# A change to a kernel

A Trainium2 kernel in Tile for eight cores. Each change is traced through the code before it is run; then its result is given, and at the end why.

## The inputs

From the reference program:

~~~python
D_MODEL = 1024
BATCH = 1
SEQ = 1024
DEPTH = 2
ROPE_THETA = 10000.0
QBLOCK = 128
NORM_EPS = 1e-6
NEG_INF = -1e30
MLA_HEADS = 8
MLA_Q_LORA = 384
MLA_KV_LORA = 256
MLA_NOPE = 64
MLA_ROPE = 32
MLA_V = 64
SWA_HEADS = 8
SWA_KV_HEADS = 2
SWA_HD = 64
SWA_WINDOW = 128
DIFF_HEADS = 4
DIFF_HD = 64
FOX_HEADS = 8
FOX_HD = 64
FORGET_BIAS_MEAN = 3.0
EVEN_WIDTH = MLA_HEADS * MLA_V + SWA_HEADS * SWA_HD
ODD_WIDTH = DIFF_HEADS * 2 * DIFF_HD + FOX_HEADS * FOX_HD
EVEN_SPLITS = [MLA_Q_LORA, MLA_KV_LORA, MLA_ROPE, SWA_HEADS * SWA_HD,
               SWA_KV_HEADS * SWA_HD, SWA_KV_HEADS * SWA_HD, EVEN_WIDTH]
ODD_SPLITS = [DIFF_HEADS * 2 * DIFF_HD, DIFF_HEADS * 2 * DIFF_HD, DIFF_HEADS * 2 * DIFF_HD,
              FOX_HEADS * FOX_HD, FOX_HEADS * FOX_HD, FOX_HEADS * FOX_HD, FOX_HEADS, ODD_WIDTH]
EVEN_IN = sum(EVEN_SPLITS)
ODD_IN = sum(ODD_SPLITS)
kernel_name = 'hybrid_mla_swa_diff_fox_block'
_drawn_inputs = setup_float32
def setup_float32(seed: int = 0) -> dict:
    key = jax.random.key(0)
    ks = jax.random.split(key, 20)
    n_even = (DEPTH + 1) // 2
    n_odd = DEPTH // 2
    def nrm(k, shape, std):
        return std * jax.random.normal(k, shape, jnp.float32)
    return {
        'x': nrm(ks[0], (BATCH, SEQ, D_MODEL), 1.0),
        'c': nrm(ks[1], (BATCH, D_MODEL), 1.0),
        'w_ada': nrm(ks[2], (DEPTH, D_MODEL, 3 * D_MODEL), 0.5 * D_MODEL ** -0.5),
        'b_ada': nrm(ks[3], (DEPTH, 3 * D_MODEL), 0.01),
        'g_pre': 1.0 + nrm(ks[4], (DEPTH, D_MODEL), 0.02),
        'g_post': 1.0 + nrm(ks[5], (DEPTH, D_MODEL), 0.02),
        'ev_w_in': nrm(ks[6], (n_even, D_MODEL, EVEN_IN), D_MODEL ** -0.5),
        'ev_q_norm': 1.0 + nrm(ks[7], (n_even, MLA_Q_LORA), 0.02),
        'ev_kv_norm': 1.0 + nrm(ks[8], (n_even, MLA_KV_LORA), 0.02),
        'ev_w_uq': nrm(ks[9], (n_even, MLA_Q_LORA, MLA_HEADS * (MLA_NOPE + MLA_ROPE)), MLA_Q_LORA ** -0.5),
        'ev_w_ukv': nrm(ks[10], (n_even, MLA_KV_LORA, MLA_HEADS * (MLA_NOPE + MLA_V)), MLA_KV_LORA ** -0.5),
        'ev_sinks': nrm(ks[11], (n_even, SWA_HEADS), 0.5),
        'ev_w_out': nrm(ks[12], (n_even, EVEN_WIDTH, D_MODEL), EVEN_WIDTH ** -0.5),
        'od_w_in': nrm(ks[13], (n_odd, D_MODEL, ODD_IN), D_MODEL ** -0.5),
        'od_forget_bias': FORGET_BIAS_MEAN + nrm(ks[14], (n_odd, FOX_HEADS), 0.5),
        'od_lambda': nrm(ks[15], (n_odd, 4, DIFF_HD), 0.1),
        'od_subln': 1.0 + nrm(ks[16], (n_odd, 2 * DIFF_HD), 0.02),
        'od_w_out': nrm(ks[17], (n_odd, ODD_WIDTH, D_MODEL), ODD_WIDTH ** -0.5),
    }
def setup_float32(seed=0):
    import zlib
    import numpy as np
    out = dict(_drawn_inputs(seed))
    spreads = {}
    factors = {'b_ada': 3.006,
     'g_pre': 5.278,
     'g_post': 6.526,
     'ev_q_norm': 8.0,
     'ev_kv_norm': 8.0,
     'ev_sinks': 8.0,
     'od_subln': 8.0}
    for name, (base, spread) in spreads.items():
        noise = np.random.default_rng([zlib.crc32(name.encode()), seed]).standard_normal(out[name].shape)
        drawn = base * np.exp(spread * noise) if base else spread * noise
        out[name] = __import__('jax').numpy.asarray(drawn.astype(out[name].dtype))
    for name, factor in factors.items():
        out[name] = (out[name] * factor).astype(out[name].dtype)
    return out
def setup_inputs():
    return {k: jnp.asarray(v).astype(jnp.bfloat16) for k, v in setup_float32(0).items()}
~~~

## The kernel

This version passes the check below. Parts that the changes do not touch are left out, as marked.

~~~python
import math
import numpy as np
import ml_dtypes
from concourse import mybir
import concourse.bass as bass
from concourse.replica_groups import get_cc_xor_peer_info
BF = mybir.dt.bfloat16
F16 = mybir.dt.float16
F32 = mybir.dt.float32
AX = mybir.AxisListType
ALU = mybir.AluOpType
ACTF = mybir.ActivationFunctionType
# ... lines 13 to 15 left out
EPS = 1e-6
# ... lines 17 to 29 left out
def _tables():
# ... lines 31 to 33 left out
    trig = np.concatenate([c64, s64, c64 * 0.125, s64 * 0.125, c32, s32, c32 * sc, s32 * sc], 1).astype(np.float32)
# ... lines 35 to 38 left out
    cb = np.concatenate([np.eye(128, dtype=np.float32), prv, own, prv.T, own.T], 1).astype(ml_dtypes.bfloat16)
    ident = np.eye(128, dtype=np.float16)
    upper = np.triu(np.ones((128, 128), np.float16))
    return trig, cb, ident, upper
HOP = 0.2
class Plan:
# ... lines 45 to 53 left out
    def add(self, eng, dur, fn, deps=(), use=(), at=0.0, bias=0.0):
        t = Plan.Task()
        t.eng, t.dur, t.fn, t.at, t.bias = eng, dur, fn, at, bias
        t.base = self.base
        t.deps = [d for d in deps if d is not None]
        t.use, t.start, t.end, t.succ = list(use), None, None, []
        t.n = len(self.tasks)
        for h in t.use:
            h.users.append(t)
        for d in t.deps:
            d.succ.append(t)
        self.tasks.append(t)
        return t
    def run(self):
        for t in reversed(self.tasks):
            t.prio = t.dur + max([u.prio + (HOP if u.eng != t.eng else 0.02) for u in t.succ] + [t.bias])
        for t in self.tasks:
            t.prio += t.base
        left, free, pools = list(self.tasks), {}, {k: [0.0] * n for k, n in self.caps.items()}
        while left:
            best = []
            for t in left:
                if any(d.end is None for d in t.deps):
                    continue
                est = max([t.at, free.get(t.eng, 0.0)] + [d.end + (HOP if d.eng != t.eng else 0.02) for d in t.deps])
# ... lines 79 to 86 left out
                best.append((est, t))
            if not best:
                raise RuntimeError("plan is stuck: " + str([(t.eng, t.n, [u.kind for u in t.use]) for t in left if all(d.end is not None for d in t.deps)]) + str({k: len(v) for k, v in pools.items()}))
# ... lines 90 to 93 left out
            for h in t.use:
                if not h.held:
                    h.held = True
                    pools[h.kind].sort()
                    pools[h.kind].pop(0)
                if all(u.end is not None for u in h.users):
                    pools[h.kind].append(max(u.end for u in h.users) + HOP)
# ... lines 101 to 103 left out
        for t in order:
            if t.eng == "PE":
# ... lines 106 to 111 left out
        for t in order:
            print("P %6.2f %s%s %s %.2f %.2f" % (t.start, " " * (12 * ["PE", "DVE", "ACT", "POOL", "LINK"].index(t.eng)), t.eng, getattr(t.fn, "__qualname__", "-").replace("kernel.<locals>.", "").replace("<locals>.", ""), t.dur, t.prio))
        print("PLAN", max(t.end for t in self.tasks))
def kernel(tc, ins, outs):
    nc = tc.nc
    V, A, G, T, S = nc.vector, nc.scalar, nc.gpsimd, nc.tensor, nc.sync
    trig_np, cb_np, ident_np, upper_np = _tables()
    trig_d = nc.inline_tensor(trig_np)
    cb_d = nc.inline_tensor(cb_np)
# ... lines 121 to 123 left out
    pid = nc.sync.partition_id()
    with tc.sbuf_pool(name="per", bufs=1) as per, tc.sbuf_pool(name="wk", bufs=2) as wk, \
            tc.psum_pool(name="ps", bufs=7) as psP, tc.psum_pool(name="psW", bufs=1) as psW, \
            nc.allow_low_precision(reason="fp16 operands"), \
            tc.manual_schedule():
        def P(shape, dt, name, tag=None):
            return per.tile(shape, dt, name=name, tag=tag or name)
        def W(shape, dt, tag, bufs=None):
            return wk.tile(shape, dt, tag=tag, name=tag, **({} if bufs is None else {"bufs": bufs}))
# ... lines 133 to 140 left out
        rF = P([128, 8, 324], F16, "rF")
        oM = P([128, 8, 64], F16, "oM")
        oS = P([128, 8, 64], F16, "oS")
        oD = P([128, 8, 128], F16, "oD")
        oF = P([128, 8, 64], F16, "oF")
        xall = P([128, 8, 1024], BF, "xall")
        cw = P([8, 128], BF, "cw")
        S.dma_start(out=cw[:], in_=ins["c"].rearrange("b (k p) -> (b k) p", p=128))
        id8 = P([8, 8], BF, "id8")
        A.dma_start(out=id8[:], in_=id8_d[:])
        wada0 = P([128, 8, 384], BF, "wada0", "wada")
        S.dma_start(out=wada0[:], in_=ins["w_ada"][0].rearrange("(k p) n -> p k n", p=128))
        bv = P([6, 128], BF, "bv")
        G.dma_start(out=bv[:], in_=ins["b_ada"].rearrange("l (k p) -> (l k) p", p=128))
        cb = P([128, 640], BF, "cb")
# ... lines 156 to 174 stand in the diff
        w0g = P([128, 8, 1024], BF, "w0g", "T3")
        wo0 = P([128, 8, 1024], BF, "wo0", "T4")
        wo0d = ins["ev_w_out"][0].rearrange("(k p) n -> p k n", p=128)
        w1d = ins["od_w_in"][0].rearrange("(k p) n -> p k n", p=128)
        w1qk = P([128, 8, 1024], BF, "w1qk")
        wff = P([128, 8, 8], BF, "wff")
        w1f = xall
        nsk = P([128, 1], F32, "nsk")
        sinkb = P([128, 1], BF, "sinkb")
        sinkf = P([128, 1], F32, "sinkf")
        fbias = P([128, 8], BF, "fbias")
        lamp = P([128, 256], BF, "lamp")
        subln = P([128, 128], BF, "subln")
        upper = P([128, 128], F16, "upper")
        warm = P([1, 1], F32, "warm")
        V.memset(warm[:], 0.0)
        A.activation(warm[:], warm[:], ACTF.Exp)
        mhalf = P([128, 8], F32, "mhalf")
        G.memset(mhalf[:], -0.5)
        sM = P([128, 8, 322], F16, "sM", "SA")
        sS = P([128, 8, 322], F16, "sS", "SB")
        wz = P([128, 512], BF, "wz")
        V.memset(wz[:], 0.0)
        V.memset(rM[96:128, :, 0:256], 0.0)
        V.memset(rM[96:97, :, 128:256], 1.0)
        G.memset(sM[:, :, 320:322], 1.0)
        G.memset(sS[:, :, 320:322], 1.0)
        def rsqrt(ss, n, tag):
            width = ss[0].shape[1]
            r = W([128, width], F32, tag)
            t = W([128, width], F32, tag + "t")
            if len(ss) == 2:
                V.scalar_tensor_tensor(t[:], ss[0], n * EPS, ss[1], op0=ALU.add, op1=ALU.add)
            else:
                V.tensor_scalar(t[:], ss[0], n * EPS, None, op0=ALU.add)
            G.tensor_tensor(r[:], t[:], mhalf[:, 0:width], op=ALU.pow)
            return r
# ... lines 212 to 218 stand in the diff
            def after(load, trigger):
                tc.add_manual_dep(load.ins, trigger.ins.name,
                                  mybir.DependencyInfo(mybir.DependencyClass.Sync, mybir.DependencyReason.DATA),
                                  reason="exchange before bulk load")
            wps = psW.tile([128, 512], F32, name="wps", tag="w")
            def warm_pe(n):
                for _ in range(n):
                    T.matmul(wps[:], wz[:, 0:128], wz[:], start=True, stop=True)
            def a2a(dst, src, parts=None):
                sem = sems.pop(0)
                inc = 0
                for p, a, b in parts or [(128, 0, dst.shape[2])]:
                    inc += cc.remote_dma_broadcast_einops(dst[0:p, :, a:b], src[0:p, :, a:b], remote_sem=sem,
                                                          rearrange="R p S f -> S p R f")
                cc.wait_inc(sem, inc, acquire=[dst[:]])
            def allgather(dst, src):
                sem = sems.pop(0)
                inc = cc.remote_dma_broadcast_einops(dst[:], src[:], remote_sem=sem, repeat="R p f -> S p R f")
                cc.wait_inc(sem, inc, acquire=[dst[:]])
            warm_pe(4)
            cps = pO([128, 8], BF)
# ... lines 240 to 243 left out
            A.activation(th[:], cz[:], ACTF.Tanh, scale=0.5)
            sc32 = W([128, 8], F32, "sc32")
            V.scalar_tensor_tensor(sc32[:], th[:], 1.0, cz[:], op0=ALU.add, op1=ALU.mult)
            cond = P([128, 8, 2], F16, "cond")
            V.tensor_scalar(cond[:, :, 0], sc32[:], 0.5, None, op0=ALU.mult)
            V.scalar_tensor_tensor(cond[:, :, 1], sc32[:], 0.5, cond[:, :, 0], op0=ALU.mult, op1=ALU.subtract)
            bcol = P([128, 6], F32, "bcol")
            gcol = P([128, 32], F32, "gcol")
            def ada_mm(wa, ps):
                for c in range(3):
                    for k in range(8):
                        T.matmul(ps[:, c, :], wa[:, k, c * 128:(c + 1) * 128], cond[:, k, :],
                                 start=(k == 0), stop=(k == 7))
            def ada_send(l, dst, ps):
                m = P([128, 3], F32, f"modme{l}")
                tmp = W([128, 3], F32, "adat")
                V.tensor_tensor(tmp[:], ps[:, :, 0], bcol[:, 3 * l:3 + 3 * l], op=ALU.add)
                last = V.tensor_tensor(m[:], ps[:, :, 1], tmp[:], op=ALU.add)
                allgather(dst, m)
                return last
# ... lines 264 to 278 stand in the diff
            S.dma_start(out=fbias[:], in_=ins["od_forget_bias"][0:1, :].broadcast_to([128, 8]))
# ... lines 280 to 296 stand in the diff
            V.scalar_tensor_tensor(dl[:], id32[:], r0[:], dh[:], op0=ALU.mult, op1=ALU.subtract)
            xT = [pT([128, 4, 128]) for _ in range(2)]
            for k in range(8):
                T.matmul(xT[k // 4][:, k % 4, :], xo[:, k * 128:(k + 1) * 128], dh[:], start=True, stop=False)
                T.matmul(xT[k // 4][:, k % 4, :], xo[:, k * 128:(k + 1) * 128], dl[:], start=False, stop=True)
            trig16 = P([128, 256], F16, "trig16")
            G.tensor_copy(trig16[:], trig[:, 0:256])
            latf = W([128, 640], F32, "yg", bufs=1)
            G.tensor_scalar(latf[:, 0:384], latn[:, 0:384], 384 ** 0.5, None, op0=ALU.mult)
            G.tensor_scalar(latf[:, 384:640], latn[:, 384:640], 16.0, None, op0=ALU.mult)
            G.memset(rS[64:128, :, 0:256], 0.0)
            G.memset(rS[64:65, :, 128:256], 1.0)
            def modulated(l, src, mod):
                modf = mod[:].rearrange("p r c -> p (r c)")
                a = P([128, 8], F32, f"a{l}")
                V.scalar_tensor_tensor(a[:], modf[:, 8:16], 1.0, gcol[:, 8 * l:8 + 8 * l], op0=ALU.add, op1=ALU.mult)
                h = P([128, 8, 128], F16, f"h{l}", "HT")
                for n in range(4):
                    V.tensor_scalar(h[:, n, :], src[0][:, n, :], a[:, n:n + 1], modf[:, n:n + 1], op0=ALU.mult, op1=ALU.add)
                    k = 4 + n
                    A.activation(h[:, k, :], src[1][:, n, :], ACTF.Identity, scale=a[:, k:k + 1], bias=modf[:, k:k + 1])
# ... lines 318 to 326 left out
            def rope(out, src, H, D, cos, sin, tag):
                h2 = D // 2
                t1 = W([128, H, D], F32, "r1" + tag, bufs=1)
                t2 = W([128, H, D], F32, "r2" + tag, bufs=1)
                V.tensor_tensor(t2[:, :, 0:h2], src[:, :, h2:D], sin[:, 0:h2].unsqueeze(1).broadcast_to([128, H, h2]), op=ALU.mult)
                V.tensor_tensor(t2[:, :, h2:D], src[:, :, 0:h2], sin[:, h2:D].unsqueeze(1).broadcast_to([128, H, h2]), op=ALU.mult)
                V.tensor_tensor(t1[:], src, cos.unsqueeze(1).broadcast_to([128, H, D]), op=ALU.mult)
                V.tensor_tensor(out, t1[:], t2[:], op=ALU.add)
            def rope16(out, src, H, cos, sin, tag):
                z = W([128, H, 64], F16, "rz" + tag, bufs=2)
                A.activation(z[:], src, ACTF.Identity)
                def rotate():
                    t1 = W([128, H, 64], F16, "r1" + tag, bufs=1)
                    t2 = W([128, H, 64], F16, "r2" + tag, bufs=1)
                    V.tensor_tensor(t2[:, :, 0:32], z[:, :, 32:64], sin[:, 0:32].unsqueeze(1).broadcast_to([128, H, 32]), op=ALU.mult)
                    V.tensor_tensor(t2[:, :, 32:64], z[:, :, 0:32], sin[:, 32:64].unsqueeze(1).broadcast_to([128, H, 32]), op=ALU.mult)
                    V.tensor_tensor(t1[:], z[:], cos.unsqueeze(1).broadcast_to([128, H, 64]), op=ALU.mult)
# ... lines 344 to 346 left out
            c32, s32, cq32, sq32 = (trig[:, 256 + i * 32:288 + i * 32] for i in range(4))
            zc = pS([128, 384])
            proj(zc[:], h0, w0, 0, 384, KO)
            zk = pS([128, 288])
            proj(zk[:], h0, w0, 384, 672, KO)
            ssl = W([128, 2], F32, "ssl")
            jkl = W([128, 384], BF, "junkl", bufs=1)
            A.activation(jkl[:, 0:384], zc[:], ACTF.Square, accum_out=ssl[:, 0:1])
            rq = rsqrt([ssl[:, 0:1]], 384, "rq")
            A.activation(jkl[:, 0:256], zk[:, 0:256], ACTF.Square, accum_out=ssl[:, 1:2])
            lat = W([128, 640], F16, "lat", bufs=1)
            V.scalar_tensor_tensor(lat[:, 0:384], zc[:], rq[:], latf[:, 0:384], op0=ALU.mult, op1=ALU.mult)
            rkv = rsqrt([ssl[:, 1:2]], 256, "rkv")
            krr = W([128, 1, 32], F16, "krr")
            rope(krr[:], zk[:, 256:288].rearrange("p (h d) -> p h d", h=1), 1, 32, c32, s32, "k32")
            V.scalar_tensor_tensor(lat[:, 384:640], zk[:, 0:256], rkv[:], latf[:, 384:640], op0=ALU.mult, op1=ALU.mult)
# ... lines 363 to 366 left out
            A.activation(latT[:, 0:3, :], tq[:], ACTF.Identity)
            krp = pO([128, 128])
            T.matmul(krp[64:96, :], krr[:, 0, :], ident[:], start=True, stop=True)
            krT = W([96, 128], F16, "krT", bufs=1)
            V.tensor_copy(krT[64:96, :], krp[64:96, :])
            G.tensor_copy(sM[64:96, :, 128:256], krT[64:96, :].unsqueeze(1).broadcast_to([32, 8, 128]))
# ... lines 373 to 375 left out
            A.activation(latT[:, 3:5, :], tkv[:], ACTF.Identity)
# ... lines 377 to 386 left out
            A.activation(qt[:, :, 0:64], uqn[:], ACTF.Copy, scale=96 ** -0.5)
            kTp = [pS([64, 4, 128]) for _ in range(2)]
# ... lines 389 to 393 left out
            A.activation(sM[0:64, 0:4, 128:256], kTp[0][:], ACTF.Identity)
# ... lines 395 to 398 left out
            A.activation(sM[:, :, 256:320], uv[:], ACTF.Identity)
            V.tensor_copy(sM[0:64, 4:8, 128:256], kTp[1][:])
            for g in range(2):
# ... lines 402 to 405 left out
                if g == 0:
                    m_ready = A.activation(dst, qtp[0:96], ACTF.Identity)
# ... lines 408 to 410 left out
            after(S.dma_start(out=w0g[:, :, 0:512], in_=w0d[:, :, 1440:1952]), m_ready)
            S.dma_start(out=w0g[:, :, 512:1024], in_=w0d[:, :, 1952:2464])
            V.tensor_scalar(nsk[:], sinkb[:], -1.0, None, op0=ALU.mult)
            V.tensor_copy(sinkf[:], sinkb[:])
            zrq = W([128, 8, 64], F16, "zr", bufs=2)
            zrk = W([128, 2, 64], F16, "zrk", bufs=1)
            def tiled(pieces):
                tiles = []
                for p in sorted(pieces, key=lambda p: -len(p[2])):
                    for t in tiles:
                        if sum(len(q[2]) for q in t) + len(p[2]) <= 4:
                            t.append(p)
                            break
                    else:
                        tiles.append([p])
                return tiles
            class Att:
# ... lines 428 to 433 left out
                def scores(self, pl, blocks, deps):
                    i0, m = blocks[0], len(blocks)
                    wide = not self.window and len(self.keys(blocks[-1])) > 4
                    red = W([128, 4], F32, "red", bufs=10)
                    pieces = []
                    for i in blocks:
                        js = self.keys(i)
                        for b in range(0, len(js), 4):
                            pieces.append((i, b // 4, js[b:b + 4]))
                    done = []
                    def one(tile):
                        h, h2, bx = pl.slot("ps"), pl.slot("s"), {}
                        def mm():
                            bx["t"] = t = pS([128, 512])
                            o, todo = 0, []
                            for i, c, js in tile:
# ... lines 450 to 453 left out
                                if diag:
                                    mw = 256 if self.window and len(js) == 2 else 128
                                    T.matmul(t[:, o + w - mw:o + w], identB, cb[:, 384 - mw:384], start=False, stop=True)
                                todo.append((i - i0 + c * m, o, w, 1))
# ... lines 458 to 467 left out
                        a = pl.add("PE", 0.066 * nk + 0.07 * len(tile), mm, deps, [h, h2])
                        done.append(pl.add("DVE", 0.135 * nk + 0.07 * len(tile), rd, [a], [h, h2]))
                    for tile in tiled(pieces):
                        one(tile)
                    if self.window:
                        return pl.add("DVE", 0.07, lambda: V.tensor_tensor(self.qaug[:, i0:i0 + m, 0], red[:, 0:m], nsk[:].broadcast_to([128, m]), op=ALU.min), done)
# ... lines 474 to 476 left out
                def row(self, pl, blocks, dep):
# ... lines 478 to 483 left out
                    def ev():
                        A.activation(self.r[a:b, i0:i0 + m, 0:128], bx["t"][a:b, 0:m * 128].rearrange("p (m q) -> p m q", m=m), ACTF.Identity)
                    def se():
                        self.se[i0] = W([128, 4], F32, "se", bufs=2)
                        A.activation(self.se[i0][:, 0:m], self.qaug[:, i0:i0 + m, 0], ACTF.Exp, bias=sinkf[:])
                    t = pl.add("PE", 0.07 * m, mm, [dep], [h])
# ... lines 490 to 492 left out
                def st(self, pl, blocks, dep):
                    ks = [(i, j) for i in blocks for j in self.keys(i)]
                    done = []
                    def one(part):
                        h, h2, hp, bx = pl.slot("ps"), pl.slot("t"), pl.slot("pe"), {}
                        def mm():
                            bx["t"] = t = pS([128, 4, 128])
                            for n, (i, j) in enumerate(part):
                                mask = 512 if j == i else 384 if self.window else None
                                T.matmul(t[:, n, :], self.r[:, j, 128:256], self.r[:, i, 0:128], start=True, stop=mask is None)
                                if mask is not None:
                                    T.matmul(t[:, n, :], identB, cb[:, mask:mask + 128], start=False, stop=True)
                        def ex():
                            p = W([128, 4, 128], BF, "pe", bufs=7)
                            A.activation(p[:, 0:len(part), :], bx["t"][:, 0:len(part), :], ACTF.Exp)
# ... lines 508 to 510 left out
                        t = pl.add("PE", 0.066 * (len(part) + masks), mm, [dep], [h, h2, hp])
                        done.append((set(part), hp, pl.add("ACT", 0.06 + 0.105 * len(part), ex, [t], [h, h2, hp])))
# ... lines 513 to 515 left out
                def pv(self, pl, blocks, done):
# ... lines 517 to 527 left out
                    def ev():
                        op = bx["op"]
                        den = op[:, :, dv]
                        if self.window:
                            d = W([128, 4], F32, "den", bufs=4)
                            V.tensor_tensor(d[:, 0:m], den, self.se[i0][:, 0:m], op=ALU.add)
                            den = d[:, 0:m]
                        rec = W([128, 4], F32, "rec", bufs=8)
                        V.reciprocal(rec[:, 0:m], den)
                        V.tensor_tensor(self.emit[:, i0:i0 + m, :], op[:, :, 0:dv],
                                        rec[:, 0:m].unsqueeze(2).broadcast_to([128, m, dv]), op=ALU.mult)
                    t = pl.add("PE", len(ks) * (0.034 if dv < 100 else 0.066), mm, [d[2] for d in mine], [h] + [d[1] for d in mine])
                    return pl.add("DVE", 0.2 + (0.2 if self.window else 0.0) + 0.00105 * m * dv, ev, [t, self.sdep if self.window else None], [h])
                def build(self, pl, groups, deps, step, base=0.0):
                    outs_ = []
                    for n, g in enumerate(groups):
                        pl.base = base + 2.0 * (len(groups) - 1 - n)
                        ex = self.st(pl, g, self.row(pl, g, self.scores(pl, g, deps)))
                        for b in range(0, len(g), step):
                            outs_.append(self.pv(pl, g[b:b + step], ex))
                    pl.base = 0.0
                    return outs_
            def group_T(pl, blocks, emits, deps):
# ... lines 551 to 555 left out
                t = pl.add("PE", 0.066 * len(blocks), mm, deps, [h])
                return [pl.add(e, d, lambda f=f: f(bx["t"]), [t], [h]) for e, d, f in emits]
            def project(pl, lhs, w, a, b, deps, at=0.0, parts=4, order=None, shape=None, bias=0.0):
# ... lines 559 to 567 left out
                for p in range(parts):
                    t = pl.add("PE", max(0.000514 * (b - a), 0.03) * per_, lambda p=p: mm(p), deps + [t], [h], at=at, bias=bias)
                return t, h, bx
            def gate(pl, sg, lhs, w, c, deps, at):
                t, h, bx = project(pl, lhs, w, c, c + 512, deps, at)
                hg = pl.slot("gt")
                def th():
                    bx["t"] = W([128, 512], F32, "gt", bufs=1)
                    A.activation(bx["t"][:], bx["z"][:], ACTF.Tanh, scale=0.5)
                t = pl.add("ACT", 0.5, th, [t], [h, hg])
                return pl.add("DVE", 0.62, lambda: V.scalar_tensor_tensor(sg[:, c:c + 512], bx["t"][:], 1.0, bx["z"][:], op0=ALU.add, op1=ALU.mult), [t], [h, hg])
            def gate_row(pl, l, deps):
                gp = P([128, 1024], F16, f"gp{l}", "GP")
                gpr[l] = gp
                bx = {}
                def cols():
                    gc = W([128, 8], F32, "gc")
                    G.tensor_tensor(gc[:], mods[l][:, 16:24], gcol[:, 16 + 8 * l:24 + 8 * l], op=ALU.mult)
                    bx["gb"] = gb = W([128, 8, 128], F16, "gb", bufs=1)
                    G.tensor_scalar(gb[:], gc[:].unsqueeze(2).broadcast_to([128, 8, 128]), 32.0, None, op0=ALU.mult)
                t0 = pl.add("POOL", 2.9, cols, deps)
                out = []
                for b in range(2):
# ... lines 591 to 595 left out
                    t = pl.add("PE", 0.27, mm, [t0], [h])
                    out.append(pl.add("ACT", 0.48, lambda b=b: A.activation(gp[:, b * 512:(b + 1) * 512], bx[b][:], ACTF.Identity), [t], [h]))
                return out
            def out_half(pl, og, ogT, wo, c0, ogs, ys, first, at, t=None):
                evs = []
                for n in range(2):
                    k = c0 + 2 * n
                    e = ("ACT", 0.27) if n == 0 else ("DVE", 0.2)
                    f = (lambda t, k=k: A.activation(ogT[:, k:k + 2, :], t[:], ACTF.Identity)) if n == 0 else (lambda t, k=k: V.tensor_copy(ogT[:, k:k + 2, :], t[:]))
                    evs += group_T(pl, [og[:, (k + q) * 128:(k + q + 1) * 128] for q in range(2)], [(*e, f)], [ogs[n]])
                h, bx = ys
                for y in range(2):
                    for n in range(2):
# ... lines 609 to 615 left out
                        t = pl.add("PE", 0.53, mm, [evs[n], t], [h[y]], at=at)
# ... lines 617 to 622 left out
            og0 = P([128, 1024], F16, "og0", "OG")
            ogT0 = P([128, 8, 128], F16, "ogT0", "OGT")
            box = {}
            pl = Plan({"ps": 7, "pe": 7, "gt": 1, "s": 3, "t": 2}, warm_pe)
# ... lines 627 to 633 left out
            t, hq, bq = project(pl, h0, w0, 672, 1184, [], parts=1)
            tq_ = rope_task(t, hq, bq, zrq[:], 8, cQ, sQ, "s64", lambda: bq["z"][:].rearrange("p (h d) -> p h d", h=8))
            t, hk, bk = project(pl, h0, w0, 1184, 1440, [], parts=1)
            tk_ = rope_task(t, hk, bk, zrk[:], 2, cK, sK, "k64", lambda: bk["z"][:, 0:128].rearrange("p (h d) -> p h d", h=2))
            done = [pl.add("ACT", 0.48, lambda: box.__setitem__("s_ready", A.activation(
                sS[:, :, 256:320].rearrange("p (g a) d -> p g a d", g=2),
                bk["z"][:, 128:256].rearrange("p (g d) -> p g d", g=2).unsqueeze(2).broadcast_to([128, 2, 4, 64]), ACTF.Identity)), [t], [hk])]
            for g in range(2):
                def q_ev(e, eng, g=g):
                    def run(tp):
                        dst, src = half[:, 2 * g:2 * g + 2, e, 0:128], tp[64 * e:64 * e + 64]
                        box["s_ready"] = A.activation(dst, src, ACTF.Identity)
# ... lines 646 to 649 left out
            done += group_T(pl, [zrk[:].rearrange("p h d -> p (h d)")], [
                ("ACT", 0.48, lambda tp, g=g: box.__setitem__("s_ready", A.activation(
                    sS[0:64, 4 * g:4 * g + 4, 128:256], tp[g * 64:(g + 1) * 64].broadcast_to([64, 4, 128]), ACTF.Identity))) for g in range(2)], [tk_])
            def sent_swa():
                a2a(rS, sS, [(64, 0, 256), (128, 256, 322)])
                after(S.dma_start(out=wada1[:], in_=ins["w_ada"][1].rearrange("(k p) n -> p k n", p=128)), cc.last_trigger)
                S.dma_start(out=wo0[:, 0:4, :], in_=wo0d[:, 0:4, :])
                S.dma_start(out=wo0[:, 4:8, :], in_=wo0d[:, 4:8, :])
            def clear(r_, a, b):
                G.memset(r_[64:128, a:b, 0:256], 0.0)
                if r_ is rD:
                    G.memset(rD[64:65, a:b, 128:256], 1.0)
                else:
                    G.memset(rF[64:67, a:b, 0:128], 1.0)
                    G.memset(rF[64:65, a:b, 0:128], 0.0)
            s_in = pl.add("POOL", 2.4, sent_swa, done, bias=8.0)
# ... lines 666 to 673 left out
            def sent_m():
                a2a(oM, osM)
                after(S.dma_start(out=w1qk[:, :, 0:512], in_=w1d[:, :, 0:512]), cc.last_trigger)
            def sent_s():
                a2a(oS, osS)
                after(S.dma_start(out=w1qk[:, :, 512:1024], in_=w1d[:, :, 512:1024]), cc.last_trigger)
                box["w1v"] = w1v = P([128, 8, 1024], BF, "w1v", "T3")
                S.dma_start(out=w1v[:, :, 0:512], in_=w1d[:, :, 1024:1536])
                for c in range(0, 1024, 512):
                    S.dma_start(out=w1f[:, :, c:c + 512], in_=w1d[:, :, 1536 + c:2048 + c])
                S.dma_start(out=wff[:], in_=w1d[:, :, 3072:3080])
                S.dma_start(out=w1v[:, :, 512:1024], in_=w1d[:, :, 2560:3072])
            m_out = pl.add("POOL", 1.4, sent_m, om)
            sg_ev = [gate(pl, sg0, h0, w0g, c, [], 6.5 + c / 160) for c in (0, 512)]
            s_out = pl.add("POOL", 1.4, sent_s, osw + sg_ev)
            gate_row(pl, 0, [])
            ha, ba = pl.slot("ps"), {}
# ... lines 691 to 697 stand in the diff
                V.tensor_tensor(m1[:], ba["ps"][:, :, 1], mtmp[:], op=ALU.add)
            t = pl.add("DVE", 0.15, ada1_ev, [t], [ha])
            pl.add("POOL", 1.4, lambda: allgather(mod1, m1), [t])
            def og_task(og, o, sg, c, deps):
                def run():
                    V.scalar_tensor_tensor(og[:, c:c + 256], o[:].rearrange("p h d -> p (h d)")[:, c % 512:c % 512 + 256], 0.5, sg[:, c:c + 256], op0=ALU.mult, op1=ALU.mult)
                return pl.add("DVE", 0.33, run, deps)
            ys = [pl.slot("ps"), pl.slot("ps")], {}
            ogs = [og_task(og0, oM, sg0, c, [m_out, sg_ev[0]]) for c in (0, 256)]
            t = out_half(pl, og0, ogT0, wo0, 0, ogs, ys, True, 18.0)
            ogs = [og_task(og0, oS, sg0, c, [s_out, sg_ev[1]]) for c in (512, 768)]
            out_half(pl, og0, ogT0, wo0, 4, ogs, ys, False, 21.2, t)
            pl.run()
            y0 = [ys[1][0], ys[1][1]]
            def post_norm(y, gp):
# ... lines 713 to 724 stand in the diff
            sD = P([128, 8, 386], F16, "sD", "SA")
            sF = P([128, 8, 324], F16, "sF", "SB")
            G.memset(sD[:, :, 384:386], 1.0)
            G.memset(sF[:, :, 320:324], 1.0)
            w1g = P([128, 8, 1024], BF, "w1g", "T4")
# ... lines 730 to 742 stand in the diff
            ones16 = P([128, 128], F16, "ones16")
            G.memset(ones16[:], 1.0)
            econst = P([128, 8], F32, "econst")
            G.memset(econst[:], math.e)
            qaF = P([128, 8, 3], F16, "qaF")
# ... lines 748 to 758 stand in the diff
            pl = Plan({"ps": 7, "pe": 7, "gt": 1, "s": 3, "t": 2}, warm_pe)
            sD2 = sD[0:64].rearrange("p (b e) f -> p b e f", e=2)
            sv4 = sD[:].rearrange("p (h e) f -> p h e f", e=2)
            sF2 = sF[0:64].rearrange("p (b e) f -> p b e f", e=2)
            d_done = []
            def keep(name, x):
                box[name] = x
            for n, (c_, s_) in enumerate(((cQ, sQ), (cK, sK))):
                t, h, bx = project(pl, h1, w1qk, n * 512, (n + 1) * 512, [], order=KO, parts=1)
                zr = W([128, 8, 64], F16, "zr", bufs=2)
                t = rope_task(t, h, bx, zr[:], 8, c_, s_, "s64", lambda bx=bx: bx["z"][:].rearrange("p (h d) -> p h d", h=8))
                for g in range(2):
                    def ev(e, eng, g=g, n=n):
                        def run(tp):
                            dst, src = sD2[:, 2 * g:2 * g + 2, e, n * 128:(n + 1) * 128], tp[64 * e:64 * e + 64]
                            keep("d_ready", A.activation(dst, src, ACTF.Identity)) if eng == "ACT" else V.tensor_copy(dst, src)
# ... lines 775 to 779 left out
            t = pl.add("ACT", 0.48, lambda: A.activation(sv4[:, :, 0, 256:384], bd["z"][:].rearrange("p (h d) -> p h d", h=4), ACTF.Identity), [t], [h])
            d_done.append(pl.add("POOL", 0.55, lambda: G.tensor_copy(sv4[:, :, 1, 256:384], sv4[:, :, 0, 256:384]), [t]))
            def sent_d():
                a2a(rD, sD, [(64, 0, 256), (128, 256, 386)])
                for c in range(0, 1024, 512):
                    after(S.dma_start(out=w1g[:, :, c:c + 512], in_=w1d[:, :, 3080 + c:3592 + c]), cc.last_trigger)
            d_in = pl.add("POOL", 2.6, sent_d, d_done, bias=10.0)
            f_done = []
            for n in range(2):
                h, bx = pl.slot("ps"), {}
                t = None
                for b in range(4):
# ... lines 792 to 797 left out
                    t = pl.add("PE", 0.53, mm, [t], [h])
                for e in range(2):
                    def ev(e=e, n=n, bx=bx):
                        return A.activation(sF2[:, :, e, n * 128:(n + 1) * 128], bx["z"][64 * e:64 * e + 64], ACTF.Copy, scale=0.125 if n == 0 else 1.0)
                    f_done.append(pl.add("ACT", 0.48, lambda ev=ev: keep("f_ready", ev()), [t], [h]))
            t, hf, bf_ = project(pl, h1, wff, 0, 8, [], parts=1, bias=3.0)
            fx, fab, fe, fl, fmn, lf = (P([128, 8], F32, "f" + str(n)) for n in range(6))
            def f_abs():
                V.tensor_tensor(fx[:], bf_["z"][:], fbias[:], op=ALU.add)
                V.scalar_tensor_tensor(fab[:], fx[:], -1.0, fx[:], op0=ALU.mult, op1=ALU.min)
                V.tensor_scalar(fmn[:], fx[:], 0.0, None, op0=ALU.min)
            def f_ln():
                A.activation(fl[:], fe[:], ACTF.Ln, bias=1.0)
                A.activation(warm[:], warm[:], ACTF.Tanh)
# ... lines 812 to 816 left out
            t = pl.add("POOL", 1.8, lambda: G.tensor_tensor(fe[:], econst[:], fab[:], op=ALU.pow), [t])
            t_ln = t = pl.add("ACT", 1.5, f_ln, [t])
            f_done.append(pl.add("DVE", 0.3, f_split, [t]))
            t, h, bv_ = project(pl, h1, w1v, 512, 1024, [])
            f_done.append(pl.add("ACT", 0.48, lambda: keep("f_ready", A.activation(
                sF[:, :, 256:320], bv_["z"][:].rearrange("p (h d) -> p h d", h=8), ACTF.Identity)), [t], [h]))
            def sent_f():
                a2a(rF, sF, [(64, 0, 256), (128, 256, 324)])
                for k in range(0, 8, 4):
                    after(S.dma_start(out=wo1[:, k:k + 4, :], in_=wo1d[:, k:k + 4, :]), cc.last_trigger)
            f_in = pl.add("POOL", 2.4, sent_f, f_done + [d_in])
            hs, bs = pl.slot("ps"), {}
            def fs_mm():
# ... lines 830 to 832 left out
                for i in range(7):
                    for n in range(2):
                        T.matmul(fps[:, i + 1:8], ones16[:], rF[:, i, 322 + n:323 + n].broadcast_to([128, 7 - i]), start=False, stop=(i == 6 and n == 1))
            def fs_ev():
                V.tensor_scalar(kaug[:, :, 1], bs["f"][:], -1.0, None, op0=ALU.mult)
                V.scalar_tensor_tensor(kaug[:, :, 2], bs["f"][:], -1.0, kaug[:, :, 1], op0=ALU.mult, op1=ALU.subtract)
            t = pl.add("PE", 0.4, fs_mm, [f_in], [hs])
            t = pl.add("DVE", 0.28, fs_ev, [t], [hs])
            k_in = []
            for b in range(2):
# ... lines 843 to 847 left out
                t2 = pl.add("PE", 0.27, fr_mm, [t], [h])
                k_in.append(pl.add("ACT", 0.48, lambda b=b: A.activation(rF[64:67, 4 * b:4 * b + 4, 128:256], bs[b][64:67], ACTF.Identity), [t2], [h]))
# ... lines 850 to 853 left out
            og1 = P([128, 1024], F16, "og1", "OG")
# ... lines 855 to 861 left out
            d_out = pl.add("POOL", 1.8, lambda: a2a(oD, osD), odn, bias=2.0)
            sg_ev = [gate(pl, sg1, h1, w1g, c, [d_in], 0.0) for c in (0, 512)]
            gate_row(pl, 1, [])
            def lam_a():
                bs["lt"] = lt = W([128, 2, 64], F32, "lt", bufs=1)
                lp4 = lamp[:].rearrange("p (a b d) -> p a b d", a=2, b=2)
                V.tensor_tensor(lt[:], lp4[:, :, 0, :], lp4[:, :, 1, :], op=ALU.mult)
                bs["ls"] = ls = W([128, 2], F32, "ls")
                V.tensor_reduce(ls[:], lt[:], axis=AX.X, op=ALU.add)
            def lam_b():
                bs["le"] = le = W([128, 2], F32, "le")
                A.activation(le[:], bs["ls"][:], ACTF.Exp)
# ... lines 874 to 876 left out
            t_sgd = pl.add("POOL", 1.2, lambda: G.tensor_tensor(
                sgd[:], sg1[:, 0:512].rearrange("p (h d) -> p h d", h=4), sublc[:].unsqueeze(1).broadcast_to([128, 4, 128]), op=ALU.mult), [sg_ev[0]])
            def d_combine():
                o4 = oD[:].rearrange("p (h e) f -> p h e f", e=2)
                bs["od"] = od = W([128, 4, 128], F32, "od", bufs=1)
                V.scalar_tensor_tensor(od[:], o4[:, :, 1, :], nlam[:], o4[:, :, 0, :], op0=ALU.mult, op1=ALU.add)
            def d_square():
                bs["sq"] = sqd = W([128, 4, 128], F32, "yg", bufs=1)
                G.tensor_tensor(sqd[:], bs["od"][:], bs["od"][:], op=ALU.mult)
            def d_sum():
# ... lines 887 to 889 left out
                V.tensor_scalar(t[:], ssd[:], 128 * EPS, None, op0=ALU.add)
            def d_pow():
                bs["rd"] = r = W([128, 4], F32, "rd")
                G.tensor_tensor(r[:], bs["rdt"][:], mhalf[:, 0:4], op=ALU.pow)
            def d_scale(hs_):
                for h in hs_:
                    V.scalar_tensor_tensor(og1[:, h * 128:(h + 1) * 128], bs["od"][:, h, :], bs["rd"][:, h:h + 1], sgd[:, h, :], op0=ALU.mult, op1=ALU.mult)
            t = pl.add("DVE", 0.66, d_combine, [d_out, t_lam])
            t = pl.add("POOL", 1.25, d_square, [t])
            t = pl.add("DVE", 0.7, d_sum, [t])
            t = pl.add("POOL", 1.0, d_pow, [t])
            ogs = [pl.add("DVE", 0.53, lambda n=n: d_scale((2 * n, 2 * n + 1)), [t, t_sgd]) for n in range(2)]
            ys = [pl.slot("ps"), pl.slot("ps")], {}
            t = out_half(pl, og1, ogT1, wo1, 0, ogs, ys, True, 0.0)
            f_out = pl.add("POOL", 1.4, lambda: a2a(oF, osF), ofx + [d_out])
            ogs = [og_task(og1, oF, sg1, c, [f_out, sg_ev[1]]) for c in (512, 768)]
# ... lines 906 to 915 stand in the diff
                    if rank:
                        peer = get_cc_xor_peer_info(arm.logical, rank)
                        cc.remote_dma(xall[:, rank, sl], xall[:, 0, sl], remote_sem=sem, pid=peer.peer_pid,
                                      routing_id=peer.peer_routing_id, dma_engine_mask=peer.peer_dma_mask)
                    else:
# ... lines 921 to 925 stand in the diff
~~~

## The check

Each version is built for the chip and then run in the instruction-level simulator with its race detector on. The run must end, and the outputs must be finite and agree with the reference within bounds. A version can fail by a data race, a semaphore race, a deadlock, NaN or inf, wrong values, a read of memory that it has not written, or a refusal by the build. The simulator fills memory that was never written with NaN and refuses most reads of bytes that still belong to an earlier tile. Tile gives a tile its slot at its first write; tiles of one tag take their slots in the order in which the code first writes them, while other ready work may be reordered; a deadlock over slots is found when the kernel is built.

## Change 1, to the kernel above

~~~diff
--- before.py
+++ after.py
@@ -156,19 +156,17 @@
         identB = cb[:, 0:128]
         xo = P([128, 1024], BF, "xo")
         S.dma_start(out=xo[:], in_=ins["x"][0][bass.ds(pid * 128, 128), :])
-        S.dma_start(out=cb[:], in_=cb_d[:])
         ident = P([128, 128], F16, "ident")
         S.dma_start(out=ident[:], in_=ident_d[:])
+        S.dma_start(out=cb[:, 0:128], in_=cb_d[:, 0:128])
         gv = P([32, 128], BF, "gv")
         S.dma_start(out=gv[0:16, :], in_=ins["g_pre"].rearrange("l (k p) -> (l k) p", p=128))
         S.dma_start(out=gv[16:32, :], in_=ins["g_post"].rearrange("l (k p) -> (l k) p", p=128))
         trig = P([128, 384], F32, "trig")
-        S.dma_start(out=trig[:], in_=trig_d[bass.ds(pid * 128, 128), :])
         latn = P([128, 640], BF, "latn")
-        S.dma_start(out=latn[:, 0:384], in_=ins["ev_q_norm"][0:1, :].broadcast_to([128, 384]))
-        S.dma_start(out=latn[:, 384:640], in_=ins["ev_kv_norm"][0:1, :].broadcast_to([128, 256]))
         w0 = P([128, 8, 1440], BF, "w0", "T1")
         w0d = ins["ev_w_in"][0].rearrange("(k p) n -> p k n", p=128)
+        S.dma_start(out=w0[:, 0:4, 0:384], in_=w0d[:, 0:4, 0:384])
         wu = P([128, 4352], BF, "wu")
         wuq = wu[:, 0:2304].rearrange("p (k n) -> p k n", k=3)
         wukv = wu[:, 2304:4352].rearrange("p (k n) -> p k n", k=2)
@@ -212,7 +210,7 @@
         cc_cm = tc.collective(
             replica_groups=GROUPS,
             shared_outs=[t[:] for t in (mod0, mod1, rM, rS, rD, rF, oM, oS, oD, oF, xall)],
-            sems=14,
+            sems=15,
         )
         with cc_cm as cc:
             sems = list(cc.sems)
@@ -264,15 +262,24 @@
             aps = pO([128, 3, 2])
             warm_pe(5)
             ada_mm(wada0, aps)
+            jk = W([128, 1024], BF, "junk", bufs=1)
+            ssx = W([128, 2], F32, "ssx")
+            A.activation(jk[:, 0:512], xo[:, 0:512], ACTF.Square, accum_out=ssx[:, 0:1])
+            V.scalar_tensor_tensor(jk[:, 512:1024], xo[:, 512:1024], 1.0, xo[:, 512:1024], op0=ALU.mult, op1=ALU.mult, accum_out=ssx[:, 1:2])
+            r0 = rsqrt([ssx[:, 0:1], ssx[:, 1:2]], 1024, "r0")
             bps = pF([128, 6], BF)
             T.transpose(bps[:], bv[:], id8[0:6, 0:6])
             V.tensor_copy(bcol[:], bps[:])
             mod_ready = ada_send(0, mod0, aps)
             wada1 = P([128, 8, 384], BF, "wada1", "wada")
-            after(S.dma_start(out=w0[:, :, 0:384], in_=w0d[:, :, 0:384]), mod_ready)
+            after(S.dma_start(out=w0[:, 4:8, 0:384], in_=w0d[:, 4:8, 0:384]), mod_ready)
             S.dma_start(out=w0[:, :, 384:672], in_=w0d[:, :, 384:672])
+            S.dma_start(out=latn[:, 0:384], in_=ins["ev_q_norm"][0:1, :].broadcast_to([128, 384]))
+            S.dma_start(out=latn[:, 384:640], in_=ins["ev_kv_norm"][0:1, :].broadcast_to([128, 256]))
+            S.dma_start(out=trig[:], in_=trig_d[bass.ds(pid * 128, 128), :])
             S.dma_start(out=wuq, in_=ins["ev_w_uq"][0].rearrange("(k p) n -> p k n", p=128))
             S.dma_start(out=wukv, in_=ins["ev_w_ukv"][0].rearrange("(k p) n -> p k n", p=128))
+            S.dma_start(out=cb[:, 128:640], in_=cb_d[:, 128:640])
             S.dma_start(out=w0[:, :, 672:1184], in_=w0d[:, :, 672:1184])
             S.dma_start(out=w0[:, :, 1184:1440], in_=w0d[:, :, 1184:1440])
             S.dma_start(out=sinkb[:], in_=ins["ev_sinks"][0:1, bass.ds(pid, 1)].broadcast_to([128, 1]))
@@ -280,17 +287,14 @@
             S.dma_start(out=lamp[:], in_=ins["od_lambda"][0:1].rearrange("o a b -> o (a b)").broadcast_to([128, 256]))
             S.dma_start(out=subln[:], in_=ins["od_subln"][0:1, :].broadcast_to([128, 128]))
             S.dma_start(out=upper[:], in_=upper_d[:])
-            warm_pe(3)
-            jk = W([128, 1024], BF, "junk", bufs=1)
-            ssx = W([128, 2], F32, "ssx")
-            A.activation(jk[:, 0:512], xo[:, 0:512], ACTF.Square, accum_out=ssx[:, 0:1])
-            V.scalar_tensor_tensor(jk[:, 512:1024], xo[:, 512:1024], 1.0, xo[:, 512:1024], op0=ALU.mult, op1=ALU.mult, accum_out=ssx[:, 1:2])
-            r0 = rsqrt([ssx[:, 0:1], ssx[:, 1:2]], 1024, "r0")
+            sx = P([128, 1], F32, "sx")
+            V.scalar_tensor_tensor(sx[:], ssx[:, 0:1], 1024 * EPS, ssx[:, 1:2], op0=ALU.add, op1=ALU.add)
             id32 = W([128, 128], F32, "gt", bufs=1)
             V.tensor_scalar(id32[:], ident[:], 32.0, None, op0=ALU.mult)
             gps = pO([128, 32], BF)
             T.transpose(gps[:], gv[:], identB[0:32, 0:32])
             V.tensor_copy(gcol[:], gps[:])
+            warm_pe(8)
             dh = W([128, 128], F16, "dh", bufs=1)
             V.tensor_scalar(dh[:], id32[:], r0[:], None, op0=ALU.mult)
             dl = W([128, 128], F16, "dl", bufs=1)
@@ -691,7 +695,7 @@
             def ada1_mm():
                 ba["ps"] = pS([128, 3, 2])
                 ada_mm(wada1, ba["ps"])
-            t = pl.add("PE", 0.6, ada1_mm, [], [ha], at=14.0, bias=2.0)
+            t = pl.add("PE", 0.6, ada1_mm, [], [ha], at=17.0, bias=9.0)
             m1, mtmp = P([128, 3], F32, "modme1"), P([128, 3], F32, "adat1")
             def ada1_ev():
                 V.tensor_tensor(mtmp[:], ba["ps"][:, :, 0], bcol[:, 3:6], op=ALU.add)
@@ -713,12 +717,13 @@
                 ss = W([128, 2], F32, "sy")
                 jk = W([128, 1024], BF, "junk", bufs=1)
                 yg = W([128, 1024], F32, "yg", bufs=1)
-                for h in range(2):
-                    sl = slice(h * 512, (h + 1) * 512)
-                    A.activation(jk[:, sl], y[h][:], ACTF.Square, accum_out=ss[:, h:h + 1])
-                    V.tensor_tensor(yg[:, sl], y[h][:], gp[:, sl], op=ALU.mult)
-                return yg, rsqrt([ss[:, 0:1], ss[:, 1:2]], 1024, "ry")
-            warm_pe(18)
+                a, b = slice(0, 512), slice(512, 1024)
+                A.activation(jk[:, a], y[0][:], ACTF.Square, accum_out=ss[:, 0:1])
+                V.tensor_tensor(yg[:, a], y[0][:], gp[:, a], op=ALU.mult)
+                A.activation(jk[:, b], y[1][:], ACTF.Square, accum_out=ss[:, 1:2])
+                r = rsqrt([ss[:, 0:1], ss[:, 1:2]], 1024, "ry")
+                V.tensor_tensor(yg[:, b], y[1][:], gp[:, b], op=ALU.mult)
+                return yg, r
             A.activation(warm[:], warm[:], ACTF.Ln)
             yg, r = post_norm(y0, gpr[0])
             w1v = box["w1v"]
@@ -730,13 +735,25 @@
             wo1 = P([128, 8, 1024], BF, "wo1", "T1")
             wo1d = ins["od_w_out"][0].rearrange("(k p) n -> p k n", p=128)
             x1 = P([128, 1024], F32, "x1")
-            ss1 = W([128, 2], F32, "ss1")
+            sb = W([128, 4], F32, "ss1")
             jk1 = W([128, 1024], BF, "junk", bufs=1)
+            xh = P([128, 1024], F16, "xh", "OG")
+            for b in range(2):
+                sl = slice(b * 512, (b + 1) * 512)
+                A.activation(jk1[:, sl], yg[:, sl], ACTF.Square, accum_out=sb[:, b:b + 1])
+                V.scalar_tensor_tensor(xh[:, sl], yg[:, sl], 2.0, xo[:, sl], op0=ALU.mult, op1=ALU.mult, accum_out=sb[:, 2 + b:3 + b])
+            cc_, bb_, s1_ = (W([128, 1], F32, "s1" + str(n)) for n in range(3))
+            G.tensor_tensor(cc_[:], sb[:, 0:1], sb[:, 1:2], op=ALU.add)
+            G.tensor_tensor(cc_[:], cc_[:], r[:], op=ALU.mult)
+            G.tensor_tensor(bb_[:], sb[:, 2:3], sb[:, 3:4], op=ALU.add)
+            G.tensor_tensor(bb_[:], bb_[:], cc_[:], op=ALU.add)
+            G.tensor_tensor(bb_[:], bb_[:], r[:], op=ALU.mult)
+            G.tensor_tensor(s1_[:], bb_[:], sx[:], op=ALU.add)
+            r1 = W([128, 1], F32, "r1n")
+            G.tensor_tensor(r1[:], s1_[:], mhalf[:, 0:1], op=ALU.pow)
             for b in range(2):
                 sl = slice(b * 512, (b + 1) * 512)
                 V.scalar_tensor_tensor(x1[:, sl], yg[:, sl], r[:], xo[:, sl], op0=ALU.mult, op1=ALU.add)
-                A.activation(jk1[:, sl], x1[:, sl], ACTF.Square, accum_out=ss1[:, b:b + 1])
-            r1 = rsqrt([ss1[:, 0:1], ss1[:, 1:2]], 1024, "r1n")
             mods[1] = mod1[:].rearrange("p r c -> p (r c)")
             kaug = P([128, 8, 3], F16, "kaug")
             G.memset(kaug[:], 1.0)
@@ -748,11 +765,15 @@
             G.memset(qaF[:], 1.0)
             sublc = P([128, 128], F32, "sublc")
             G.tensor_scalar(sublc[:], subln[:], 0.5 * (1.0 - LAM_INIT) * 128 ** 0.5, None, op0=ALU.mult)
-            xh = P([128, 1024], F16, "xh", "OG")
+            r32 = W([128, 1], F32, "r32")
+            V.tensor_scalar(r32[:], r1[:], 32.0, None, op0=ALU.mult)
             xhT = [pT([128, 4, 128], F16) for _ in range(2)]
             for b in range(2):
                 sl = slice(b * 512, (b + 1) * 512)
-                V.tensor_scalar(xh[:, sl], x1[:, sl], r1[:], 32.0, op0=ALU.mult, op1=ALU.mult)
+                if b == 0:
+                    V.tensor_scalar(xh[:, sl], x1[:, sl], r1[:], 32.0, op0=ALU.mult, op1=ALU.mult)
+                else:
+                    A.activation(xh[:, sl], x1[:, sl], ACTF.Copy, scale=r32[:])
                 for k in range(4 * b, 4 * b + 4):
                     T.transpose(xhT[b][:, k % 4, :], xh[:, k * 128:(k + 1) * 128], ident[:])
             h1, modf1 = modulated(1, xhT, mod1)
@@ -906,10 +927,11 @@
             out_half(pl, og1, ogT1, wo1, 4, ogs, ys, False, 0.0, t)
             pl.run()
             yg, r = post_norm([ys[1][0], ys[1][1]], gpr[1])
-            recv = [sems.pop(0) for _ in range(4)]
-            cols = [slice(c * 256, (c + 1) * 256) for c in range(4)]
+            cols = [slice(0, 128), slice(128, 256), slice(256, 512), slice(512, 768), slice(768, 1024)]
+            recv = [sems.pop(0) for _ in cols]
+            ready = []
             for sl in cols:
-                x2_ready = V.scalar_tensor_tensor(xall[:, 0, sl], yg[:, sl], r[:], x1[:, sl], op0=ALU.mult, op1=ALU.add)
+                ready.append(V.scalar_tensor_tensor(xall[:, 0, sl], yg[:, sl], r[:], x1[:, sl], op0=ALU.mult, op1=ALU.add))
             for arm in tc.SwitchCoreId([mybir.EngineType.Pool], n=128):
                 rank = arm.logical % 8
                 for sl, sem in zip(cols, recv):
@@ -921,5 +943,7 @@
                         total = sum(bin(get_cc_xor_peer_info(arm.logical + r_, r_).peer_dma_mask).count("1") for r_ in range(1, 8))
                         cc.wait_inc(sem, total, acquire=[xall[:, 1:8, sl]])
             od_ = outs[0][0].rearrange("(r p) d -> p r d", p=128)
+            for a, b, n in ((0, 512, 2), (512, 1024, 4)):
+                after(S.dma_start(out=od_[:, 0, a:b], in_=xall[:, 0, a:b]), ready[n])
             for sl in cols:
-                after(S.dma_start(out=od_[:, :, sl], in_=xall[:, :, sl]), x2_ready)
+                after(S.dma_start(out=od_[:, 1:8, sl], in_=xall[:, 1:8, sl]), ready[-1])
~~~

### Trace

1. Hunks in order.
 - Constant loads: `cb` is split into columns 0:128 and 128:640, `w0[:, 0:4, 0:384]` is loaded early, and the loads of `trig` and `latn` move later.
 - `sems=14` becomes 15.
 - The `ssx`/`r0` block moves ahead of `ada_send`. `sx` is new, and `warm_pe(3)` becomes a later `warm_pe(8)`.
 - `ada1_mm` gets `at=17.0, bias=9.0`.
 - `post_norm` is unrolled, with `rsqrt` before the second product. `warm_pe(18)` goes.
 - `r1` comes from `sb` (four sums), `cc_`, `bb_`, `s1_` and `sx`. `xh` (F16, tag "OG") becomes the output of the cross product.
 - The second half of `xh` moves to ScalarE with `r32`.
 - The final exchange uses five column slices, and the output DMA is split into row 0 and rows 1:8.

2. Is any moved load read before it is written? `identB` is `cb[:, 0:128]`, and the transpose into `gps` reads only that, after its load. The mask columns are read in `Att.scores` and `Att.st`, behind the load of `cb[:, 128:640]`. `trig` is first read by `G.tensor_copy(trig16[:], trig[:, 0:256])` and `latn` by the `latf` lines, both after the moved DMAs in code. `w0` is covered by 0:4 and 4:8 over columns 0:384, then by 384:672. All bytes have a writer.

3. Can the SP queue block itself? The DMA of `w0[:, 4:8, 0:384]` waits on `mod_ready`, the second add in `ada_send`. That add needs `bcol` (from `bv`, loaded from Pool), `aps` (`wada0`, `cond`) and the earlier VectorE work. VectorE now first squares `xo`, whose DMA precedes the blocked one. None of `trig`, `latn` or the upper part of `cb` is needed, so no cycle appears in the printed lines. Lines 240 to 243 are left out.

4. Semaphore count. The pops are `mod0`, `rM`, `rS`, `oM`, `oS`, `mod1`, `rD`, `rF`, `oD` and `oF`: ten, assuming that the left-out lines hold the `rM` exchange. Five final slices make 15, equal to `sems=15`. Each slice has its own semaphore, so no wait can be met by another slice's increment.

5. `ada1_mm` has no deps, and `wada1` is loaded in `sent_swa`, so the emitted order matters. The `at` rises from 14.0 to 17.0, which moves the read later. The larger bias only raises priority once the task may start. It holds one "ps" slot until `ada1_ev`, which waits on it alone, so no slot cycle is visible. The planner's choice lines 79 to 93 are partly left out.

6. `post_norm`: ScalarE and VectorE both read `y[0]`, then both read `y[1]`. The PSUM page of the Trainium skill says that two engines in the same bank and quadrant collide, even read against read. Tile orders any same-bank pair of two engines within a tensor, so the order ACT then DVE holds for each y tile. `rsqrt` touches only SBUF.

7. Algebra of `r1`. With x1 = r·yg + xo, the sum of squares is r²Σyg² + rΣ2·yg·xo + Σxo². `cc_` = Σyg²·r. `bb_` = (Σ2·yg·xo + `cc_`)·r. `s1_` adds `sx` = Σxo² + 1024·EPS. The identity holds, and `pow` with `mhalf` = −0.5 gives the same `r1` as before. `sx` and `r` are still live. All Pool operands are [128,1] fp32 in SBUF.

8. Tags. "OG" at bufs=1 is first written by `og0`, `xh`, `og1` in that order, and `og0`'s readers (the transposes of `out_half`) are already issued. "junk" and "yg" follow the same rule, with `yg` read last by `x1` before `sqd` takes the slot. The old `r1nt` tag goes and a few [128,1] tiles come. Space growth is small.

9. `xh` as a sink: does 2·yg·xo fit F16, whose largest finite value is 65504? `yg` is y·`gp` before the factor r, so its size depends on the inputs.
 - `gp` = gate·g_post·32. The gate has std about 0.5·0.6 = 0.3, and g_post is about 6.53, so `gp` has rms about 63.
 - h has rms about 5.28·1.04 = 5.5, so projections have std about 5.5 and silu of the gate has rms about 3.9.
 - MLA values are about 8 (ev_kv_norm times 8). Their scores have std near 50, so attention is almost one-hot and o stays near 8. SWA values are about 5.5, with scores near 30.
 - og is then about 31 and 21, and y = og @ wo has rms about 27.
 - `yg` has rms about 27·63 = 1700, and 2·yg·xo about 3400.

10. Over 128 rows on eight cores and 1024 columns there are about one million products of three near-normal factors. Overflow needs a product near 65504/3400 = 19. For a column with gate at 3.2σ, |x·y| must pass about 6 in unit terms, which happens with probability about 7e-4, or 0.7 times in 1024 rows. At 2.7σ it is about 0.2 per column. Summed over columns, a handful of elements is expected to exceed 65504. With y 15% smaller, one or two remain. The old code never put this product in F16: its sinks were BF, and `xh` held only normalised values.

11. Does that inf reach a result? `accum_out=sb[...]` sums on VectorE, whose compute is fp32 internally, so the sums stay finite if taken before the cast. Both halves of `xh` are then overwritten, by `V.tensor_scalar` and by `A.activation(..., Copy, scale=r32[:])`, before the transposes read them. Thus an inf in `xh` is dead data. It fails only if non-finite values are refused on the way, or if the sum takes the cast value. The Trainium skill does not say whether the cast saturates.

12. `A.activation(xh[:, sl], x1[:, sl], ACTF.Copy, scale=r32[:])`: the ScalarE page allows scale as a [128,1] pointer, and `r32` is written by VectorE just before. Legal.

13. Final slices: `ready[2]` is the write of 256:512 and `ready[4]` that of 768:1024. Tile also tracks all writes of `xall[:, 0, a:b]`. Rows 1:8 are acquired per slice with `acquire=[xall[:, 1:8, sl]]`. The row-0 DMAs only read bytes that the remote DMAs also only read, and the DRAM ranges are disjoint. This closes.

14. Weighing. Ordering, counts and algebra close on the printed lines. The one open fault is the raw product `2·yg·xo` written as F16 into `xh`. By magnitude it likely passes 65504 in a few elements, giving inf on the way even though later writes replace it. Whether that is caught is not settled by the code, so the forecast leans narrowly to a non-finite value. A pass would rest on the overwrite of `xh` and on fp32 accumulation.

Verdict before the run: it produces NaN or inf (chance of passing: 47 in 100).

### Result

The version passed the check.

## Why change 1 passed

A near version was refused by the build:

~~~text
ValueError: Not enough space for pool "wk" with 36.3125 kb per partition, max_allocated=0 in MemoryType.SB. There was 35.21875 kb per partition left
Pool allocated at kernel.py:146
~~~

From that version to this one:

~~~diff
--- before.py
+++ after.py
@@ -738,9 +738,9 @@
             sb = W([128, 4], F32, "ss1")
             jk1 = W([128, 1024], BF, "junk", bufs=1)
-            jk2 = W([128, 1024], BF, "junk2", bufs=1)
+            xh = P([128, 1024], F16, "xh", "OG")
             for b in range(2):
                 sl = slice(b * 512, (b + 1) * 512)
                 A.activation(jk1[:, sl], yg[:, sl], ACTF.Square, accum_out=sb[:, b:b + 1])
-                V.scalar_tensor_tensor(jk2[:, sl], yg[:, sl], 2.0, xo[:, sl], op0=ALU.mult, op1=ALU.mult, accum_out=sb[:, 2 + b:3 + b])
+                V.scalar_tensor_tensor(xh[:, sl], yg[:, sl], 2.0, xo[:, sl], op0=ALU.mult, op1=ALU.mult, accum_out=sb[:, 2 + b:3 + b])
             cc_, bb_, s1_ = (W([128, 1], F32, "s1" + str(n)) for n in range(3))
             G.tensor_tensor(cc_[:], sb[:, 0:1], sb[:, 1:2], op=ALU.add)
@@ -768,5 +768,4 @@
             r32 = W([128, 1], F32, "r32")
             V.tensor_scalar(r32[:], r1[:], 32.0, None, op0=ALU.mult)
-            xh = P([128, 1024], F16, "xh", "OG")
             xhT = [pT([128, 4, 128], F16) for _ in range(2)]
             for b in range(2):
~~~

The rule comes from the message: pool "wk" must fit in what is left per partition. The near version wrote the cross product into `jk2 = W([128, 1024], BF, "junk2", bufs=1)`, which is 1024 × 2 = 2048 bytes in "wk". The build wanted 36.3125 KiB with 35.21875 left, 1.09375 KiB short. Hunk 1 drops `jk2`, so "wk" needs 34.3125 KiB and has 0.90625 KiB (928 bytes) to spare.

The replacement costs no space: `xh = P([128, 1024], F16, "xh", "OG")` stood in the near version too, in hunk 2, and shares tag "OG" with `og0` and `og1`. It is only first written earlier. That is the place that could break. `og0` comes first, its transposes in `out_half` are issued before `post_norm`, and `yg` depends on their result, so the slot is free. `og1` is first written later.

The product left in `xh` is scratch. Only `accum_out=sb[:, 2 + b:3 + b]` is used, and both halves are rewritten by `V.tensor_scalar` and `A.activation(xh[:, sl], x1[:, sl], ACTF.Copy, scale=r32[:])` before `T.transpose` reads them.

On a chip. No chip run of this version is shown, and a pass in the simulator leaves that open.

The trace in hindsight. Step 14 went wrong. It took a possible F16 overflow of `2·yg·xo` for a likely failure, although step 11 had already shown the value to be dead: the sum goes to the F32 tile `sb`, VectorE computes in fp32 by its page, and both halves of `xh` are overwritten before the transposes. The statement of the check asks that the outputs be finite, and no path from the stored product to an output exists. Step 14 left open whether an inf in dead scratch would be refused, and still leaned to a failure on it. Whether any element passed 65504 is not shown by the run; step 9's sizes also rest on an unchecked near one-hot attention.

Step 8 was right that "OG" is free and that growth is small: `s10` to `s12` and `r32` come and `r1nt` goes, about 192 bytes in "wk" with two buffers each at 32-byte padding. It did not see that writing the product into `xh`, which is on "OG" anyway, avoids a 2 KiB junk tile, which is what decides the build.

To carry over. When a rewrite stores a by-product only for its `accum_out`, check whether the sink reuses an existing tag or adds a tile, and whether the stored value is overwritten before anyone reads it; an overflow in the cast to such a sink on VectorE matters only if it has a reader.
